# Mixer attention: scores and head outputs issued by head pairs, with a new placement between the projection matmuls and new slot counts

A Trainium2 kernel in Tile, reviewed for correctness before it was run.

## The reference

~~~python
import jax
import jax.numpy as jnp
from jax import lax
import numpy as np
D_MODEL = 1024
BATCH = 1
SEQ = 256
DEPTH = 1
D_MIX = D_MODEL
D_POOL = D_MIX // 2
D_ATTN = D_MIX - D_POOL
POOL_WINDOWS = (2, 4, 8, 16)
N_POOL_GROUPS = len(POOL_WINDOWS)
POOL_GROUP_DIM = D_POOL // N_POOL_GROUPS
HEAD_DIM = 64
N_HEADS = D_ATTN // HEAD_DIM
DILATION_PAIRS = ((128, 1), (512, 4), (2048, 16))
Q_BLOCK = 128
D_PROJ_IN = D_POOL + 3 * D_ATTN
D_FF = 2816
N_MOD = 9
EPS = 1e-6
kernel_name = "hybrid_pool_dilated_attn_macaron_block"
def rmsnorm(x, g):
    xf = x.astype(jnp.float32)
    y = xf * lax.rsqrt(jnp.mean(xf * xf, axis=-1, keepdims=True) + EPS)
    return (y * g.astype(jnp.float32)).astype(x.dtype)
def modulate(n, shift, scale):
    return n * (1 + scale) + shift
def swiglu(n, w_gate, w_up, w_down):
    return (jax.nn.silu(n @ w_gate) * (n @ w_up)) @ w_down
def alibi_slopes(n_heads):
    return jnp.exp2(-8.0 * jnp.arange(1, n_heads + 1, dtype=jnp.float32) / n_heads)
def multiscale_pool(u, w_pool, pool_scale):
    B, S, C = u.shape
    uf = u.astype(jnp.float32)
    cs0 = jnp.pad(jnp.cumsum(uf, axis=1), ((0, 0), (1, 0), (0, 0)))
    t = jnp.arange(S)
    groups = []
    for g, w in enumerate(POOL_WINDOWS):
        sl = slice(g * POOL_GROUP_DIM, (g + 1) * POOL_GROUP_DIM)
        csg = cs0[..., sl]
        lower = jnp.pad(csg[:, :S + 1 - w], ((0, 0), (w - 1, 0), (0, 0)))
        count = jnp.minimum(t + 1, w).astype(jnp.float32)[None, :, None]
        mean = (csg[:, 1:] - lower) / count
        groups.append(mean - uf[..., sl])
    pooled = jnp.stack(groups, axis=2)
    y = jnp.einsum('bsgc,gcd->bsgd', pooled, w_pool.astype(jnp.float32)).reshape(B, S, C)
    return (y * pool_scale.astype(jnp.float32)).astype(u.dtype)
def dilated_attention(q, k, v):
    B, S, H, Dh = q.shape
    n_blk = S // Q_BLOCK
    slopes = alibi_slopes(H)
    scale = Dh ** -0.5
    def block(i):
        t0 = i * Q_BLOCK
        t = t0 + jnp.arange(Q_BLOCK)
        qb = lax.dynamic_slice_in_dim(q, t0, Q_BLOCK, axis=1).astype(jnp.float32) * scale
        mxs, dens, nums = [], [], []
        for window, dil in DILATION_PAIRS:
            dist = dil * jnp.arange(window // dil + 1)
            idx = t[:, None] - dist[None, :]
            valid = idx >= 0
            idx = jnp.maximum(idx, 0)
            kg = jnp.take(k, idx, axis=1).astype(jnp.float32)
            vg = jnp.take(v, idx, axis=1).astype(jnp.float32)
            s = jnp.einsum('bqhd,bqjhd->bqhj', qb, kg)
            s = s - slopes[:, None] * dist.astype(jnp.float32)[None, :]
            s = jnp.where(valid[None, :, None, :], s, -jnp.inf)
            mx = jnp.max(s, axis=-1)
            p = jnp.exp(s - mx[..., None])
            dens.append(jnp.sum(p, axis=-1))
            nums.append(jnp.einsum('bqhj,bqjhd->bqhd', p, vg))
            mxs.append(mx)
        m_all = jnp.stack(mxs)
        w_r = jnp.exp(m_all - jnp.max(m_all, axis=0))
        num = sum(w_r[r][..., None] * nums[r] for r in range(len(DILATION_PAIRS)))
        den = sum(w_r[r] * dens[r] for r in range(len(DILATION_PAIRS)))
        return (num / den[..., None]).astype(q.dtype)
    out = lax.map(block, jnp.arange(n_blk))
    return jnp.moveaxis(out, 0, 1).reshape(B, S, H, Dh)
def hybrid_mixer(n, w_in, w_pool, pool_scale, w_out):
    B, S, _ = n.shape
    z = n @ w_in
    u, q, k, v = jnp.split(z, [D_POOL, D_POOL + D_ATTN, D_POOL + 2 * D_ATTN], axis=-1)
    y_pool = multiscale_pool(u, w_pool, pool_scale)
    hs = (B, S, N_HEADS, HEAD_DIM)
    y_attn = dilated_attention(q.reshape(hs), k.reshape(hs), v.reshape(hs)).reshape(B, S, D_ATTN)
    return jnp.concatenate([y_pool, y_attn], axis=-1) @ w_out
def setup_inputs(seed: int = 0) -> dict:
    key = jax.random.key(seed)
    ks = jax.random.split(key, 20)
    f32 = jnp.float32
    L, D = DEPTH, D_MODEL
    def nrm(k, shape, fan_in, mult=1.0):
        return jax.random.normal(k, shape, f32) * (mult * fan_in ** -0.5)
    def gain(k, shape):
        return 1.0 + 0.05 * jax.random.normal(k, shape, f32)
    return {
        "x": jax.random.normal(ks[0], (BATCH, SEQ, D), f32),
        "c": jax.random.normal(ks[1], (BATCH, D), f32),
        "w_ada": nrm(ks[2], (L, D, N_MOD * D), D, 0.5),
        "b_ada": 0.02 * jax.random.normal(ks[3], (L, N_MOD * D), f32),
        "g_ffn1": gain(ks[4], (L, D)),
        "w1_gate": nrm(ks[5], (L, D, D_FF), D),
        "w1_up": nrm(ks[6], (L, D, D_FF), D),
        "w1_down": nrm(ks[7], (L, D_FF, D), D_FF),
        "g_mix": gain(ks[8], (L, D)),
        "w_in": nrm(ks[9], (L, D, D_PROJ_IN), D),
        "w_pool": nrm(ks[10], (L, N_POOL_GROUPS, POOL_GROUP_DIM, POOL_GROUP_DIM), POOL_GROUP_DIM),
        "pool_scale": gain(ks[11], (L, D_POOL)),
        "w_out": nrm(ks[12], (L, D_MIX, D), D_MIX),
        "g_ffn2": gain(ks[13], (L, D)),
        "w2_gate": nrm(ks[14], (L, D, D_FF), D),
        "w2_up": nrm(ks[15], (L, D, D_FF), D),
        "w2_down": nrm(ks[16], (L, D_FF, D), D_FF),
        "g_final": gain(ks[17], (D,)),
    }
def reference(x, c, w_ada, b_ada, g_ffn1, w1_gate, w1_up, w1_down, g_mix, w_in, w_pool,
              pool_scale, w_out, g_ffn2, w2_gate, w2_up, w2_down, g_final):
    h = x
    for l in range(DEPTH):
        mod = (jax.nn.silu(c) @ w_ada[l] + b_ada[l])[:, None, :]
        sh1, sc1, gt1, sh2, sc2, gt2, sh3, sc3, gt3 = jnp.split(mod, N_MOD, axis=-1)
        n = modulate(rmsnorm(h, g_ffn1[l]), sh1, sc1)
        h = h + 0.5 * gt1 * swiglu(n, w1_gate[l], w1_up[l], w1_down[l])
        n = modulate(rmsnorm(h, g_mix[l]), sh2, sc2)
        h = h + gt2 * hybrid_mixer(n, w_in[l], w_pool[l], pool_scale[l], w_out[l])
        n = modulate(rmsnorm(h, g_ffn2[l]), sh3, sc3)
        h = h + 0.5 * gt3 * swiglu(n, w2_gate[l], w2_up[l], w2_down[l])
    return rmsnorm(h, g_final)
_drawn_inputs = setup_inputs
def setup_inputs(seed=0):
    import zlib
    import numpy as np
    out = dict(_drawn_inputs(seed))
    spreads = {}
    factors = {'b_ada': 2.884, 'g_ffn1': 7.643, 'g_mix': 5.079, 'pool_scale': 5.448, 'g_ffn2': 7.552}
    for name, (base, spread) in spreads.items():
        noise = np.random.default_rng([zlib.crc32(name.encode()), seed]).standard_normal(out[name].shape)
        drawn = base * np.exp(spread * noise) if base else spread * noise
        out[name] = jnp.asarray(drawn.astype(out[name].dtype))
    for name, factor in factors.items():
        out[name] = (out[name] * factor).astype(out[name].dtype)
    return out
~~~

## The kernel before

This version passed the check below.

~~~python
from contextlib import ExitStack, contextmanager
import numpy as np
import concourse.bass as bass
import concourse.tile as tile
from concourse import mybir
from concourse.bass import ts
from concourse.masks import make_identity
from concourse._compat import with_exitstack
F32 = mybir.dt.float32
F32R = mybir.dt.float32r
AF = mybir.ActivationFunctionType
ALU = mybir.AluOpType
P = 128
S = 256
NT = S // P
D = 1024
KD = D // P
DFF = 2816
NCH = DFF // 256
NMOD = 9
HEADS = 8
DH = 64
WINDOWS = (2, 4, 8, 16)
EPS = 1e-6
SH1, SC1, GT1, SH2, SC2, GT2, SH3, SC3, GT3 = range(NMOD)
LEAD = 4
HOLD = 4
AHEAD = 5
URGENT = 400
TURN = 3
TURN1 = 3
TURN2 = 3
AFTER1 = 3
T2 = 3
WOUT = (2, 0, 1, 3)
ADA = -60
EARLY = 0
FIRST = (0, 1, 4, 5, 2, 3)
WF1 = (1, 22)
WMIX = (4, 12)
WLEAD = (0, 4)
RAW = 4
SPIN = (4, 8, 8, 5)
PARTS = 11
PAD = 336
def lead_set(f, j):
    return (0, 1, 2, 3) if f == 1 or j < KD // 2 else (0, 1, 4, 5)
def plan():
    def pairs(m):
        return [("ada", (m * KD + 2 * i, m * KD + 2 * i + 1)) for i in range(KD // 2)]
    def both(sc, sh):
        return [("ada", (sc * KD + j, sh * KD + j)) for j in range(KD)]
    def ffn(f, first):
        units = []
        for ci in range(first, NCH):
            units += [("gu", (f, ci, 0)), ("gu", (f, ci, 1))]
            if 0 < ci < NCH - HOLD + 1:
                units.append(("down", (f, ci - 1)))
        return units + [("down", (f, ci)) for ci in range(NCH - HOLD, NCH)]
    def weave(main, extra, start, stop):
        out, done = [], 0
        for i, u in enumerate(main):
            out.append(u)
            upto = min(max(i + 1 - start, 0), stop - start) * len(extra) // (stop - start)
            out += extra[done:upto]
            done = max(done, upto)
        return out
    order = []
    first, third = both(SC1, SH1), both(SC3, SH3)
    for j in range(KD):
        if j == KD // 2:
            order += [("gu", (0, ci, 0)) for ci in (4, 5)]
        order += [first[j], ("lead", (0, j))]
    f1 = [("gu", (0, ci, 1)) for ci in (2, 3)] + [("down", (0, ci)) for ci in FIRST[:-1]]
    f1 += [u if u != ("down", (0, 5)) else ("down", (0, FIRST[-1])) for u in ffn(0, 6)]
    order += weave(f1, pairs(GT1) + both(SC2, SH2) + pairs(GT2)[:EARLY], *WF1)
    mix = [("win", (ci, h)) for ci in (1, 2, 3, 0) for h in range(2)] + [("wout", i) for i in WOUT]
    order += weave(mix, pairs(GT2)[EARLY:] + third[:KD // 2], *WMIX)
    order += weave([("lead", (1, j)) for j in range(KD)], third[KD // 2:], *WLEAD)
    f2 = ffn(1, LEAD)
    f2 = f2[:2] + [("down", (1, ci)) for ci in range(LEAD - 1)] + f2[2:]
    order += weave(f2, pairs(GT3), 8, len(f2) - 8)
    return order
def pack(inp):
    def f(name):
        return np.asarray(inp[name])
    adaT = f("w_ada")[0].T.reshape(NMOD * KD, P, D)
    gu, down = [], []
    for i in (1, 2):
        g = f(f"w{i}_gate")[0].reshape(KD, P, NCH, 256)
        u = f(f"w{i}_up")[0].reshape(KD, P, NCH, 256)
        gu.append(np.stack([g, u], axis=3))
        down.append(f(f"w{i}_down")[0].reshape(NCH, 2, P, D))
    win = f("w_in")[0].reshape(2, 4, P, 4, 512)
    wout = f("w_out")[0].reshape(4, 2, P, D)
    order = plan()
    w = np.empty((len(order), P, 2048), np.float32)
    for i, (kind, a) in enumerate(order):
        if kind == "ada":
            w[i].reshape(P, 2, D)[:] = adaT[list(a)].transpose(1, 0, 2)
        elif kind == "lead":
            w[i].reshape(P, LEAD, 2, 256)[:] = gu[a[0]][a[1], :, list(lead_set(*a))].transpose(1, 0, 2, 3)
        elif kind == "gu":
            w[i].reshape(P, 4, 2, 256)[:] = gu[a[0]][4 * a[2]:4 * a[2] + 4, :, a[1]].transpose(1, 0, 2, 3)
        elif kind == "down":
            w[i].reshape(P, 2, D)[:] = down[a[0]][a[1]].transpose(1, 0, 2)
        elif kind == "win":
            w[i].reshape(P, 4, 512)[:] = win[a[1], :, :, a[0]].transpose(1, 0, 2)
        else:
            w[i].reshape(P, 2, D)[:] = wout[a].transpose(1, 0, 2)
    vec = np.concatenate([
        f("b_ada")[0].reshape(NMOD * KD, P).T,
        f("g_ffn1")[0].reshape(KD, P).T,
        f("g_mix")[0].reshape(KD, P).T,
        f("g_ffn2")[0].reshape(KD, P).T,
        f("pool_scale")[0].reshape(4, P).T,
    ], axis=1)
    x = f("x")[0].reshape(NT, P, D).transpose(1, 0, 2).reshape(P, NT * D)
    wpool = f("w_pool")[0].transpose(1, 0, 2).reshape(P, 4 * P)
    return {
        "w": w, "vec": np.ascontiguousarray(vec), "x": np.ascontiguousarray(x),
        "c": np.ascontiguousarray(f("c")), "gf": np.ascontiguousarray(f("g_final")).reshape(1, D),
        "wpool": np.ascontiguousarray(wpool), "band": band(), "bias": bias_table(),
    }
def band():
    t = np.arange(S)
    out = np.zeros((P, 4, 2 * P + 16), np.float32)
    for g, win in enumerate(WINDOWS):
        cnt = np.minimum(t + 1, win).astype(np.float64)
        d = t[None, :] - t[:, None]
        b = np.where((d >= 0) & (d < win), 1.0 / cnt[None, :], 0.0) - (d == 0)
        out[:, g, :P + 16] = b[:P, :P + 16]
        out[:, g, P + 16:] = b[P:, P:]
    return out
def bias_table():
    d = P + np.arange(P)[:, None] - np.arange(S)[None, :]
    cnt = (d <= 128).astype(int) + (d % 4 == 0) + (d % 16 == 0)
    ok = (d >= 0) & (cnt > 0)
    out = np.empty((P, HEADS, S), np.float32)
    for h in range(HEADS):
        slope = 2.0 ** -(8.0 * (h + 1) / HEADS)
        out[:, h] = np.where(ok, slope * d - np.log(np.maximum(cnt, 1)), 1e30)
    return out.reshape(P, HEADS * S)
@with_exitstack
def block_kernel(ctx, tc, w, vec, x, c, gf, wpool, bandd, biasd, out):
    nc = tc.nc
    order = plan()
    const = ctx.enter_context(tc.tile_pool(name="const", bufs=1))
    tiny = ctx.enter_context(tc.tile_pool(name="tiny", bufs=2))
    lay = ctx.enter_context(tc.tile_pool(name="lay", bufs=1))
    rawp = ctx.enter_context(tc.tile_pool(name="rawp", bufs=RAW))
    hip = ctx.enter_context(tc.tile_pool(name="hip", bufs=PARTS))
    lop = ctx.enter_context(tc.tile_pool(name="lop", bufs=PARTS))
    npool = ctx.enter_context(tc.tile_pool(name="npool", bufs=3))
    work = ctx.enter_context(tc.tile_pool(name="work", bufs=2))
    dram = ctx.enter_context(tc.tile_pool(name="dram", bufs=1, space=bass.MemoryType.DRAM))
    accp = ctx.enter_context(tc.tile_pool(name="accp", bufs=4, space=bass.MemoryType.PSUM))
    psp = ctx.enter_context(tc.tile_pool(name="psp", bufs=4, space=bass.MemoryType.PSUM))
    mm = nc.tensor.matmul
    urgent = lambda: tc.high_priority(offset=URGENT)
    ffn1_pool = tc.tile_pool(name="ffn1", bufs=1, reuse_waits="tile")
    fp = [ffn1_pool.__enter__()]
    h = const.tile([P, NT * D], F32, name="h")
    cb = const.tile([P, D], F32, name="cb")
    ident = const.tile([P, P], F32, name="ident")
    lay.tile([P, PAD // 4], F32, name="lay")
    crow = work.tile([P, D], F32, name="crow", tag="gt", bufs=1)[0:1, :]
    vecs = const.tile([P, vec.shape[1]], F32, name="vecs")
    nc.sync.dma_start(h[:, 0:D], x[:, 0:D])
    nc.scalar.dma_start(crow, c)
    nc.sync.dma_start(h[:, D:2 * D], x[:, D:2 * D])
    nc.scalar.dma_start(vecs, vec)
    G1, PS = NMOD * KD, NMOD * KD + 3 * KD
    mod = const.tile([P, NMOD * KD], F32, name="mod")
    acol = const.tile([P, 3 * KD], F32, name="acol")
    make_identity(nc, ident)
    gains = const.tile([P, 3 * KD], F32, name="gains")
    mhalf = const.tile([P, 1], F32, name="mhalf")
    nc.gpsimd.memset(mhalf, -0.5)
    deps = const.tile([P, 1], F32, name="deps")
    nc.gpsimd.memset(deps, D * EPS)
    ones = work.tile([KD, P], F32, name="ones", tag="gs", bufs=1)[0:1, :]
    nc.vector.memset(ones, 1.0)
    pos = [0]
    ready = {}
    bulk = []
    queues = {}
    casts = {}
    done_mod = set()
    place = {u: i for i, u in enumerate(order)}
    def order_dep(late, early, reason):
        tc.add_manual_dep(late, early.name, mybir.DependencyInfo(
            mybir.DependencyClass.NoSync, mybir.DependencyReason.DATA), reason=reason)
    @contextmanager
    def in_order():
        traced = nc.cur_bb.bb.instructions
        done, last = len(traced), {}
        yield last
        for i in traced[done:]:
            if i.engine in last:
                order_dep(i, last[i.engine][1], "in order")
            last[i.engine] = (last.get(i.engine, (i,))[0], i)
    def line_up(*groups):
        for (_, early), (late, _) in zip(groups, groups[1:]):
            order_dep(late, early, "line up")
    def halves_of(units, e):
        return [(casts[u, s][e],) * 2 for u in units for s in range(2)]
    def behind(cast, unit, kind):
        units, first = queues.get(cast.ins.engine, ((1e9, 1e9), None))
        if unit >= units[kind]:
            order_dep(cast.ins, first, "casts later")
    def casts_after(firsts, units):
        for f in firsts:
            queues[f.engine] = (units, f)
        for cast in bulk:
            if any(cast[0].ins.engine == f.engine for f in firsts):
                behind(*cast)
    def note(cast, unit, kind):
        bulk.append((cast, unit, kind))
        behind(cast, unit, kind)
    def fetch():
        i = pos[0]
        pos[0] += 1
        kind, a = order[i]
        raw = rawp.tile([P, 2048], F32, name=f"raw{i}", tag="raw")
        nc.sync.dma_start(raw, w[i])
        if kind == "ada":
            with tc.high_priority(offset=ADA if i >= 2 * KD else 0):
                for s, m in enumerate(a):
                    r = raw[:, ts(s, D)]
                    note(nc.vector.tensor_tensor_reduce(
                        r, r, cb, 1.0, vecs[:, m:m + 1], ALU.mult, ALU.add, mod[:, m:m + 1]), i, 1)
                    done_mod.add(m)
            return
        his, los = [], []
        for s in range(2):
            hi = hip.tile([P, 1024], F32R, name=f"hi{i}_{s}", tag="hi")
            lo = lop.tile([P, 1024], F32R, name=f"lo{i}_{s}", tag="lo")
            n = 1024 // (2 if i in (1, 2 * KD - 1) else 1)
            for o in range(0, 1024, n):
                src = raw[:, s * 1024 + o:s * 1024 + o + n]
                note(nc.scalar.copy(hi[:, o:o + n], src), i + s / 2, 0)
                note(nc.vector.tensor_tensor(lo[:, o:o + n], src, hi[:, o:o + n].bitcast(F32), ALU.subtract), i + s / 2, 0)
                casts[order[i], s] = bulk[-2][0].ins, bulk[-1][0].ins
            his.append(hi)
            los.append(lo)
        ready[(kind, a)] = (his, los)
    def cols(halves, i):
        return halves[i // 2][:, ts(i % 2, 512)]
    def want(kind, a):
        i = place[(kind, a)]
        n = sum(1 for k, _ in order[i + 1:pos[0]] if k != "ada") if pos[0] > i else -1
        while pos[0] < len(order) and n < AHEAD:
            n += order[pos[0]][0] != "ada"
            fetch()
        return ready[(kind, a)]
    def split(hi_ap, lo_ap, src):
        nc.scalar.copy(hi_ap, src)
        nc.vector.tensor_tensor(lo_ap, src, hi_ap.bitcast(F32), ALU.subtract)
    def turn(src, name):
        pt = psp.tile([P, 4, P], F32, name=name, tag="ps")
        for i in range(4):
            nc.tensor.transpose(pt[:, i, :], src[:, ts(i, P)], ident)
        return pt
    def new_n(tag):
        return (npool.tile([P, KD, P], F32R, name=f"nh{tag}", tag="nh"),
                npool.tile([P, KD, P], F32R, name=f"nl{tag}", tag="nl"))
    chain = {}
    def norm_rows(t, tag, accs, g, units):
        ss = None
        for b in range(2):
            tmp = work.tile([P, 512], F32, name=f"res{tag}{b}", tag="t2", bufs=T2)
            nc.vector.tensor_tensor(tmp, accs[b], g[:, ts(b, 512)], ALU.mult)
            hs = h[:, t * D + b * 512:t * D + b * 512 + 512]
            nc.vector.tensor_tensor(hs, hs, tmp, ALU.add)
            v = tiny.tile([P, 1], F32, name=f"v{tag}{b}", tag="v")
            nc.vector.tensor_tensor_reduce(tmp, hs, hs, 1.0, D * EPS if ss is None else ss, ALU.mult, ALU.add, v)
            ss = v
        r = tiny.tile([P, 1], F32, name=f"r{tag}", tag="r")
        nc.gpsimd.tensor_tensor(r, ss, mhalf, ALU.pow)
        xs = [work.tile([P, 512], F32, name=f"xs{tag}{b}", tag="t2", bufs=T2) for b in range(2)]
        rows = [nc.scalar.activation(xs[0], h[:, t * D:t * D + 512], AF.Copy, scale=r),
                nc.vector.tensor_scalar(xs[1], h[:, t * D + 512:t * D + D], r, None, ALU.mult)]
        casts_after([i.ins for i in rows], units)
        chain[tag, "rows"] = [(i.ins, i.ins) for i in rows]
        return xs
    def norm_mod(xs, which, shm, tag, t=None, xT=None):
        nh, nl = new_n(tag)
        with urgent(), in_order() as last:
            for b in range(2):
                pt = turn(xs[b], f"xt{tag}{b}")
                if xT is not None and b == 1:
                    nc.scalar.copy(xT[:, :, ts(t, P)], pt)
                    continue
                n32 = work.tile([P, 4, P], F32, name=f"n32{tag}{b}", tag="t2", bufs=T2)
                for i in range(4):
                    j = 4 * b + i
                    a, s = acol[:, which * KD + j:which * KD + j + 1], mod[:, shm * KD + j:shm * KD + j + 1]
                    nc.scalar.activation(nh[:, j, :], pt[:, i, :], AF.Identity, bias=s, scale=a)
                    nc.scalar.activation(n32[:, i, :], pt[:, i, :], AF.Identity, bias=s, scale=a)
                    if i % 2:
                        nc.vector.tensor_tensor(nl[:, j - 1:j + 1, :], n32[:, i - 1:i + 1, :],
                                                nh[:, j - 1:j + 1, :].bitcast(F32), ALU.subtract)
        chain[tag, "mod"] = [last[nc.scalar.engine], last[nc.vector.engine]]
        return nh, nl
    def scale_cols(which, scm, lo=0, hi=KD):
        assert all(m * KD + j in done_mod for j in range(lo, hi) for m in (scm, scm - 1))
        nc.vector.scalar_tensor_tensor(
            acol[:, which * KD + lo:which * KD + hi], mod[:, scm * KD + lo:scm * KD + hi], 1.0,
            gains[:, which * KD + lo:which * KD + hi], ALU.add, ALU.mult)
    def gate_rows(gtm, factor):
        assert all(gtm * KD + j in done_mod for j in range(KD))
        pt = psp.tile([KD, P], F32, name=f"gp{gtm}", tag="ps")
        nc.tensor.transpose(pt, mod[:, ts(gtm, KD)], ident)
        sb = work.tile([KD, P], F32, name=f"gs{gtm}", tag="gs", bufs=1)
        nc.scalar.activation(sb, pt, AF.Copy, scale=factor)
        d = dram.tile([KD, P], F32, name=f"gd{gtm}", tag=f"gd{gtm}")
        nc.scalar.dma_start(d, sb)
        g = work.tile([P, D], F32, name=f"gt{gtm}", tag="gt", bufs=1)
        nc.scalar.dma_start(g, d.rearrange("(o a) b -> o (a b)", o=1).to_broadcast([P, D]))
        return g
    def gemm(ps, nh, nl, k, whi, wlo, first, last):
        mm(ps, nh[:, k, :], whi, start=first, stop=False)
        mm(ps, nl[:, k, :], whi, start=False, stop=False)
        mm(ps, nh[:, k, :], wlo, start=False, stop=last)
    def ffn_chunk(f, ci, n, t, between={}):
        ps = psp.tile([P, 512], F32, name=f"gu{f}_{ci}_{t}", tag="ps")
        for hf in range(2):
            hi, lo = want("gu", (f, ci, hf))
            for k in range(4):
                if 4 * hf + k in between:
                    between[4 * hf + k]()
                gemm(ps, n[t][0], n[t][1], 4 * hf + k, cols(hi, k), cols(lo, k),
                     hf == 0 and k == 0, hf == 1 and k == 3)
        return ps
    def swiglu(f, ci, t, ps, pr=None):
        with urgent():
            sg = fp[0].tile([P, 256], F32, name=f"sg{f}_{ci}_{t}", tag="sg", bufs=2)
            nc.scalar.activation(sg, ps[:, 0:256], AF.Silu)
            if pr is None:
                pr = fp[0].tile([P, 256], F32, name=f"pr{f}_{ci}_{t}", tag="pr", bufs=4)
            nc.vector.tensor_tensor(pr, sg, ps[:, 256:512], ALU.mult)
        return pr
    def hidden_t(f, ci, t, pr):
        pt = psp.tile([P, 2, P], F32, name=f"ht{f}_{ci}_{t}", tag="ps")
        for i in range(2):
            nc.tensor.transpose(pt[:, i, :], pr[:, ts(i, P)], ident)
        hh = fp[0].tile([P, 2, P], F32R, name=f"hh{f}_{ci}_{t}", tag="hh", bufs=8)
        hl = fp[0].tile([P, 2, P], F32R, name=f"hl{f}_{ci}_{t}", tag="hl", bufs=8)
        with urgent():
            split(hh, hl, pt)
        return hh, hl
    def down(f, ci, t, hid, accs, banks=(0, 1)):
        hi, lo = want("down", (f, ci))
        hh, hl = hid
        for k in range(2):
            first, last = ci == 0 and k == 0, ci == NCH - 1 and k == 1
            for (a, ww, st, sp) in ((hh, hi, first, False), (hl, hi, False, False), (hh, lo, False, last)):
                for b in banks:
                    mm(accs[b], a[:, k, :], cols(ww, 2 * k + b), start=st, stop=sp)
    def new_acc(tag):
        return [[accp.tile([P, 512], F32, name=f"acc{tag}{t}{b}", tag="acc") for b in range(2)] for t in range(NT)]
    def lead_mod(which, scm, j, src, n):
        want("lead", (which // 2, j))
        with urgent():
            scale_cols(which, scm, j, j + 1)
            a, sh = acol[:, which * KD + j:which * KD + j + 1], mod[:, (scm - 1) * KD + j:(scm - 1) * KD + j + 1]
            n32 = work.tile([P, S], F32, name=f"n32l{which}{j}", tag="t2", bufs=T2)
            for t in range(NT):
                nc.scalar.activation(n[t][0][:, j, :], src[:, ts(t, P)], AF.Identity, bias=sh, scale=a)
            ends = [nc.scalar.activation(n32, src, AF.Identity, bias=sh, scale=a)]
            for t in range(NT):
                ends.append(nc.vector.tensor_tensor(n[t][1][:, j, :], n32[:, ts(t, P)], n[t][0][:, j, :].bitcast(F32),
                                                    ALU.subtract))
            if which == 0:
                u = place["lead", (0, j)]
                casts_after([i.ins for i in ends], (u + 0.5, u + 1))
    def lead_step(f, j, n, items, banks, tt=range(NT)):
        hi, lo = want("lead", (f, j))
        passes = ((0, hi), (1, hi), (0, lo))
        end = KD - 1 if f == 1 else KD // 2 - 1
        if j % (end + 1) < end:
            steps = [(p, ci, t) for p in range(3) for ci in items for t in tt]
        else:
            steps = [(p, ci, t) for ci in items for t in tt for p in range(3)]
        for p, ci, t in steps:
            a, ww = passes[p]
            last = j == KD - 1 or (ci, j) in ((2, end), (3, end))
            mm(banks[ci][t], n[t][a][:, j, :], cols(ww, lead_set(f, j).index(ci)), start=j == 0 and p == 0,
               stop=last and p == 2)
    def lead_out(f, banks, chunks):
        prl = [fp[0].tile([P, 4, 256], F32, name=f"prl{f}{b}", tag="prl", bufs=2) for b in range(2)]
        return {ci: [swiglu(f, ci, t, banks[ci][t], prl[i // 2][:, 2 * (i % 2) + t, :]) for t in range(NT)]
                for i, ci in enumerate(chunks)}
    def ffn_rest(f, ci0, n, prev, pci, accs, finish, gate):
        hid = {}
        for ci in range(ci0, NCH):
            ps0 = ffn_chunk(f, ci, n, 0)
            pr0 = swiglu(f, ci, 0, ps0)
            hid[pci] = [hidden_t(f, pci, t, prev[t]) for t in range(NT)]
            ps1 = ffn_chunk(f, ci, n, 1)
            pr1 = swiglu(f, ci, 1, ps1)
            if pci < NCH - HOLD:
                for t in range(NT):
                    down(f, pci, t, hid[pci][t], accs[t])
            prev, pci = [pr0, pr1], ci
            if ci == NCH - 2:
                gate()
        last = range(NCH - HOLD, NCH)
        for ci in last[:-1]:
            down(f, ci, 0, hid[ci][0], accs[0])
        hid[NCH - 1] = [hidden_t(f, NCH - 1, t, prev[t]) for t in range(NT)]
        down(f, NCH - 1, 0, hid[NCH - 1][0], accs[0])
        after = finish(0)
        for banks in ((0, 1),) if f == 0 else ((0,), (1,)):
            for ci in last:
                if after and ci == last[TURN]:
                    after()
                down(f, ci, 1, hid[ci][1], accs[1], banks)
    spin_ps = accp.tile([P, 2 * P], F32, name="spin", tag="acc")
    spin_in = ident.bitcast(mybir.dt.bfloat16)
    def spin(n):
        for _ in range(n):
            mm(spin_ps, spin_in[:, 0:P], spin_in, start=True, stop=True)
    def x_rows(t, b):
        return nc.scalar.activation(xs[t][:, ts(b, 512)], h[:, t * D + b * 512:t * D + b * 512 + 512], AF.Copy, scale=rs[t])
    def x_keep(t, b, pt):
        nc.scalar.copy(xT[b][:, :, ts(t, P)], pt)
    raw = [rawp.tile([P, 2048], F32, name=f"raw{i}", tag="raw") for i in range(2)]
    for r, ww in zip(raw, (w[0], w[1])):
        for s in range(2):
            nc.sync.dma_start(r[:, ts(s, D)], ww[:, ts(s, D)])
    pos[0] = 2
    his = [hip.tile([P, 1024], F32R, name=f"hi1_{s}", tag="hi") for s in range(2)]
    los = [lop.tile([P, 1024], F32R, name=f"lo1_{s}", tag="lo") for s in range(2)]
    ready[order[1]] = (his, los)
    xT = [fp[0].tile([P, 4, S], F32, name=f"xT{b}", tag="prl", bufs=2) for b in range(2)]
    xs, rs, turned = [], [], []
    n1 = [new_n(f"a{t}") for t in range(NT)]
    with in_order() as last:
        spin(SPIN[0])
        for b in range(2):
            pc = psp.tile([P, 512], F32, name=f"pc{b}", tag="ps")
            mm(pc, ones, crow[:, ts(b, 512)], start=True, stop=True)
            nc.scalar.activation(cb[:, ts(b, 512)], pc, AF.Silu)
        for t in range(NT):
            spin(SPIN[1 + t])
            xs.append(hip.tile([P, D], F32, name=f"xs{t}", tag="hi"))
            v = tiny.tile([P, 1], F32, name=f"vx{t}", tag="v")
            ht = h[:, ts(t, D)]
            nc.vector.tensor_tensor_reduce(xs[t], ht, ht, 1.0, D * EPS, ALU.mult, ALU.add, v)
            rs.append(tiny.tile([P, 1], F32, name=f"rx{t}", tag="r"))
            nc.gpsimd.tensor_tensor(rs[t], v, mhalf, ALU.pow)
            x_rows(t, 0)
            turned.append(turn(xs[t][:, 0:512], f"xt{t}0"))
        spin(SPIN[3])
        nc.vector.tensor_scalar(gains, vecs[:, G1:PS], float(D) ** 0.5, None, ALU.mult)
        for s, m in enumerate(order[0][1]):
            r = raw[0][:, ts(s, D)]
            nc.vector.tensor_tensor_reduce(r, r, cb, 1.0, vecs[:, m:m + 1], ALU.mult, ALU.add, mod[:, m:m + 1])
            done_mod.add(m)
        scale_cols(0, SC1, 0, 1)
        a, sh = acol[:, 0:1], mod[:, SH1 * KD:SH1 * KD + 1]
        n32 = work.tile([P, S], F32, name="n32l00", tag="t2", bufs=T2)
        for q in range(4):
            src = raw[1][:, ts(q, 512)]
            hi, lo = his[q // 2][:, ts(q % 2, 512)], los[q // 2][:, ts(q % 2, 512)]
            if q == 0:
                nc.vector.tensor_copy(hi, src)
                for t in range(NT):
                    nc.scalar.activation(n1[t][0][:, 0, :], turned[t][:, 0, :], AF.Identity, bias=sh, scale=a)
                    nc.vector.tensor_scalar(n32[:, ts(t, P)], turned[t][:, 0, :], a, sh, ALU.mult, ALU.add)
                for t in range(NT):
                    nc.vector.tensor_tensor(n1[t][1][:, 0, :], n32[:, ts(t, P)], n1[t][0][:, 0, :].bitcast(F32),
                                            ALU.subtract)
            else:
                nc.scalar.copy(hi, src)
                if q < 3:
                    x_keep(q - 1, 0, turned[q - 1])
            nc.vector.tensor_tensor(lo, src, hi.bitcast(F32), ALU.subtract)
    casts_after([last[e][1] for e in last if e in (nc.scalar.engine, nc.vector.engine)], (2, 2))
    nm = {}
    lead = {ci: [(psp if ci > 1 else accp).tile([P, 512], F32, name=f"ld{t}{ci}", tag="ps" if ci > 1 else "acc")
                 for t in range(NT)] for ci in range(LEAD)}
    for j in range(KD // 2):
        if j:
            lead_mod(0, SC1, j, xT[0][:, j, :], n1)
        lead_step(0, j, n1, (2, 3, 0, 1) if j else range(LEAD), lead)
        if j == 1:
            for t in range(NT):
                note(x_rows(t, 1), 4, 0)
    part = {}
    for ci in (2, 3):
        for t in range(NT):
            part[ci, t] = fp[0].tile([P, 512], F32, name=f"part{ci}{t}", tag="part", bufs=4)
            with urgent():
                nc.scalar.copy(part[ci, t], lead[ci][t])
    for ci in (4, 5):
        x_keep(ci - 4, 1, turn(xs[ci - 4][:, 512:D], f"xt{ci - 4}1"))
        lead[ci] = [psp.tile([P, 512], F32, name=f"ld{t}{ci}", tag="ps") for t in range(NT)]
        hi, lo = want("gu", (0, ci, 0))
        for t in range(NT):
            for k in range(KD // 2):
                gemm(lead[ci][t], n1[t][0], n1[t][1], k, cols(hi, k), cols(lo, k), k == 0, False)
    for j in range(KD // 2, KD):
        lead_mod(0, SC1, j, xT[1][:, j - KD // 2, :], n1)
        lead_step(0, j, n1, (4, 5, 0, 1), lead)
    prs = lead_out(0, lead, (4, 5, 0, 1))
    def second_half(ci, t):
        ps = psp.tile([P, 512], F32, name=f"sh{t}{ci}", tag="ps")
        hi, lo = want("gu", (0, ci, 1))
        for k in range(KD // 2):
            gemm(ps, n1[t][0], n1[t][1], KD // 2 + k, cols(hi, k), cols(lo, k), k == 0, k == KD // 2 - 1)
        pt = part[ci, t]
        with urgent():
            nc.vector.tensor_tensor(pt, pt, ps, ALU.add)
        return swiglu(0, ci, t, pt, pt[:, 0:256])
    def hids(ci):
        return [hidden_t(0, ci, t, prs[ci][t]) for t in range(NT)]
    def both_down(ci, hid):
        for t in range(NT):
            down(0, ci, t, hid[t], nm["acc"][t])
    def finish1(t):
        with urgent():
            if t == 0:
                scale_cols(1, SC2)
            xs = norm_rows(t, f"b{t}", nm["acc"][t], nm["g"],
                           (place["win", (1, 1)] + 0.5 if t == 0 else place["win", (3, 0)], place["win", (1, 0)] + 1))
        def after():
            nm[t] = norm_mod(xs, 1, SH2, f"b{t}")
            if t == 1:
                r0, m0, r1, m1 = [chain[f"b{u}", kind] for u in range(NT) for kind in ("rows", "mod")]
                soon = [halves_of([("win", (1, 1)), ("win", (2, 0))], e)[1:] for e in range(2)]
                late = [halves_of([("win", (2, 1))], e) for e in range(2)]
                line_up(r0[0], *soon[0], m0[0], *late[0], r1[0], m1[0])
                line_up(r0[1], *soon[1], m0[1])
                line_up(r1[1], *late[1], m1[1])
        return after
    prs[2] = [second_half(2, t) for t in range(NT)]
    h0 = hids(0)
    prs[3] = [second_half(3, 0)]
    h1 = hids(1)
    prs[3].append(second_half(3, 1))
    nm["acc"] = new_acc("f0")
    both_down(0, h0)
    h4 = hids(4)
    both_down(1, h1)
    h5 = hids(5)
    both_down(4, h4)
    h2 = hids(2)
    both_down(5, h5)
    both_down(2, h2)
    ffn_rest(0, 6, n1, prs[3], 3, nm["acc"], finish1, lambda: nm.update(g=gate_rows(GT1, 0.5)))
    ffn1_pool.__exit__(None, None, None)
    mix_pool = tc.tile_pool(name="mix", bufs=1, reuse_waits="tile")
    xp = mix_pool.__enter__()
    def zchunk(ci, t, scale=1.0, between={}):
        ps = accp.tile([P, 512], F32, name=f"zp{ci}{t}", tag="acc")
        for hf in range(2):
            hi, lo = want("win", (ci, hf))
            for k in range(4):
                if 4 * hf + k in between:
                    between[4 * hf + k]()
                gemm(ps, nm[t][0], nm[t][1], 4 * hf + k, cols(hi, k), cols(lo, k),
                     hf == 0 and k == 0, hf == 1 and k == 3)
        z = xp.tile([P, 512], F32, name=f"z{ci}{t}", tag="z", bufs=4)
        with urgent():
            nc.scalar.activation(z, ps, AF.Copy, scale=scale)
        return z
    qT = xp.tile([P, 4, S], F32, name="qT")
    kT = xp.tile([P, 4, S], F32, name="kT")
    probs = {}
    def scores(hd):
        hp, o = hd // 2, (hd % 2) * DH
        ps = psp.tile([P, 384], F32, name=f"sc{hd}", tag="ps")
        mm(ps[:, 0:P], qT[o:o + DH, hp, 0:P], kT[o:o + DH, hp, 0:P], start=True, stop=True)
        mm(ps[:, P:3 * P], qT[o:o + DH, hp, P:S], kT[o:o + DH, hp, :], start=True, stop=True)
        with urgent():
            if hd % 2 == 0:
                scores.bias = xp.tile([P, 2 * S], F32, name=f"bias{hd}", tag="bias", bufs=4)
                nc.scalar.dma_start(scores.bias, biasd[:, hd * S:hd * S + 2 * S])
            bias = scores.bias[:, ts(hd % 2, S)]
            p = xp.tile([P, 384], F32, name=f"p{hd}", tag="p", bufs=3)
            mx = tiny.tile([P, 2], F32, name=f"mx{hd}", tag="mx", bufs=4)
            den = tiny.tile([P, 2], F32, name=f"den{hd}", tag="den", bufs=4)
            rec = tiny.tile([P, 2], F32, name=f"rec{hd}", tag="rec", bufs=4)
            for t, sl in ((0, slice(0, P)), (1, slice(P, 3 * P))):
                nc.vector.tensor_tensor_reduce(p[:, sl], ps[:, sl], bias[:, P:S] if t == 0 else bias, 1.0, 3e38,
                                               ALU.add, ALU.min, mx[:, t:t + 1])
                nc.scalar.activation(p[:, sl], p[:, sl], AF.Exp, bias=mx[:, t:t + 1], scale=-1.0,
                                     accum_out=den[:, t:t + 1])
            nc.vector.reciprocal(rec, den)
            for t, sl in ((0, slice(0, P)), (1, slice(P, 3 * P))):
                nc.vector.tensor_scalar(p[:, sl], p[:, sl], rec[:, t:t + 1], None, ALU.mult)
        probs[hd] = p
    def heads_out(hp, v, y):
        pts = []
        for hd in (2 * hp, 2 * hp + 1):
            pt = psp.tile([P, 3, P], F32, name=f"pt{hd}", tag="ps")
            for i in range(3):
                nc.tensor.transpose(pt[:, i, :], probs[hd][:, ts(i, P)], ident)
            sb = xp.tile([P, 384], F32, name=f"pts{hd}", tag="pts", bufs=2)
            with urgent():
                nc.scalar.copy(sb, pt.rearrange("p a b -> p (a b)"))
            pts.append(sb)
        ps = psp.tile([P, S], F32, name=f"yt{hp}", tag="ps")
        for e in range(2):
            hd = 2 * hp + e
            o = slice(e * DH, e * DH + DH)
            mm(ps[o, :], v[0][:, ts(hd, DH)], pts[e][:, 0:S], start=True, stop=False)
            mm(ps[o, P:S], v[1][:, ts(hd, DH)], pts[e][:, S:384], start=False, stop=True)
        with urgent():
            for t in range(NT):
                split(y[t][0][:, 4 + hp, :], y[t][1][:, 4 + hp, :], ps[:, ts(t, P)])
    def pool_group(g, u, y):
        bands = xp.tile([P, 2 * P + 16], F32, name=f"bands{g}", tag="bands", bufs=4)
        nc.scalar.dma_start(bands, bandd[:, g])
        wp = xp.tile([P, P], F32, name=f"wp{g}", tag="wp", bufs=4)
        nc.scalar.dma_start(wp, wpool[:, ts(g, P)])
        ps = psp.tile([P, S], F32, name=f"po{g}", tag="ps")
        mm(ps[:, 0:P], u[0][:, ts(g, P)], bands[:, 0:P], start=True, stop=True)
        mm(ps[:, P:S], u[1][:, ts(g, P)], bands[:, P + 16:], start=True, stop=False)
        mm(ps[:, P:P + 16], u[0][:, ts(g, P)], bands[:, P:P + 16], start=False, stop=True)
        pl = xp.tile([P, S], F32, name=f"pl{g}", tag="pl", bufs=1)
        with urgent():
            nc.scalar.copy(pl, ps)
        p2 = psp.tile([P, S], F32, name=f"pw{g}", tag="ps")
        mm(p2, wp, pl, start=True, stop=True)
        with urgent():
            sc = vecs[:, PS + g:PS + g + 1]
            for t in range(NT):
                yh, yl = y[t]
                nc.scalar.activation(yh[:, g, :], p2[:, ts(t, P)], AF.Copy, scale=sc)
                nc.vector.scalar_tensor_tensor(yl[:, g, :], p2[:, ts(t, P)], sc, yh[:, g, :].bitcast(F32),
                                               ALU.mult, ALU.subtract)
    after = finish1(1)
    QS = -DH ** -0.5
    y = [new_n(f"y{t}") for t in range(NT)]
    z = {}
    def turn_heads(name, dst, t):
        def go():
            pt = turn(z[name], f"t{name}")
            with urgent():
                nc.scalar.copy(dst[:, :, ts(t, P)], pt)
        return go
    z["q0"] = zchunk(1, 0, QS)
    z["k0"] = zchunk(2, 0, 1.0, {AFTER1: after, 5: turn_heads("q0", qT, 0)})
    z["q1"] = zchunk(1, 1, QS, {3: turn_heads("k0", kT, 0)})
    z["k1"] = zchunk(2, 1, 1.0, {3: turn_heads("q1", qT, 1)})
    sc = [lambda hd=hd: scores(hd) for hd in range(HEADS)]
    ho = [lambda hp=hp: heads_out(hp, (z["v0"], z["v1"]), y) for hp in range(HEADS // 2)]
    z["v0"] = zchunk(3, 0, 1.0, {3: turn_heads("k1", kT, 1), 6: sc[0], 7: sc[1]})
    z["v1"] = zchunk(3, 1, 1.0, {1: sc[2]})
    z["u0"] = zchunk(0, 0, 1.0, {1: ho[0], 3: sc[3], 4: sc[4], 7: ho[1]})
    sc[5]()
    z["u1"] = zchunk(0, 1, 1.0, {1: sc[6], 3: ho[2], 4: sc[7], 6: lambda: nm.update(g2=gate_rows(GT2, 1.0))})
    for g in range(4):
        pool_group(g, (z["u0"], z["u1"]), y)
    ho[3]()
    mix_pool.__exit__(None, None, None)
    ffn2_pool = tc.tile_pool(name="ffn2", bufs=1, reuse_waits="tile")
    fp[0] = ffn2_pool.__enter__()
    acc2 = new_acc("m")
    xT3 = fp[0].tile([P, 4, S], F32, name="xT3", tag="prl", bufs=2)
    def wout(t, banks, after=None):
        for n, i in enumerate(WOUT):
            if after and n == TURN1:
                after()
            hi, lo = want("wout", i)
            yh, yl = y[t]
            for kk in range(2):
                k = 2 * i + kk
                for (a, ww, st, sp) in ((yh, hi, n + kk == 0, False), (yl, hi, False, False),
                                        (yh, lo, False, n == 3 and kk == 1)):
                    for b in banks:
                        mm(acc2[t][b], a[:, k, :], cols(ww, 2 * kk + b), start=st, stop=sp)
    n3 = {}
    def finish2(t):
        with urgent():
            if t == 0:
                scale_cols(2, SC3, 0, KD // 2)
            xs = norm_rows(t, f"c{t}", acc2[t], nm["g2"],
                           (place["lead", (1, 1)] + 0.5, place["lead", (1, 2)]) if t == 0 else
                           (place["lead", (1, 4)], place["lead", (1, 2)]))
        def after():
            n3[t] = norm_mod(xs, 2, SH3, f"c{t}", t, xT3)
            if t == 1:
                r0, m0, r1, m1 = [chain[f"c{u}", kind] for u in range(NT) for kind in ("rows", "mod")]
                soon = [halves_of([("lead", (1, 1)), ("lead", (1, 2))], e)[1:] for e in range(2)]
                late = [halves_of([("lead", (1, 3))], e) for e in range(2)]
                line_up(r0[0], *soon[0], m0[0], *late[0], r1[0], m1[0])
                line_up(r0[1], *soon[1], m0[1])
                line_up(r1[1], *late[1], m1[1])
        return after
    wout(0, (0, 1))
    after = finish2(0)
    wout(1, (0, 1), after)
    after = finish2(1)
    lead = [[None] * NT for ci in range(LEAD)]
    for t in range(NT):
        for ci in range(LEAD):
            lead[ci][t] = (psp if ci > 1 else accp).tile([P, 512], F32, name=f"le{t}{ci}", tag="ps" if ci > 1 else "acc")
        for j in range(KD // 2):
            if t == 0 and j == TURN2:
                after()
            lead_step(1, j, n3, range(LEAD), lead, (t,))
    for j in range(KD // 2, KD):
        lead_mod(2, SC3, j, xT3[:, j - KD // 2, :], n3)
        lead_step(1, j, n3, (2, 3, 0, 1), lead)
    gfb = fp[0].tile([P, D], F32, name="gfb")
    nc.scalar.dma_start(gfb, gf.to_broadcast([P, D]))
    nc.scalar.mul(gfb, gfb, float(D) ** 0.5)
    def finish3(t):
        with urgent():
            o = fp[0].tile([P, D], F32, name=f"o{t}", tag="prl", bufs=2)
            ss = tiny.tile([P, 4], F32, name=f"sso{t}", tag="sso", bufs=1)
            ht, g = h[:, ts(t, D)], nm["g3"]
            for part in (((0, 512),), ((512, 768), (768, D))):
                acc_b = nm["acc"][t][part[0][0] // 512]
                for a, b in part:
                    nc.vector.tensor_tensor(o[:, a:b], acc_b[:, a % 512:(b - 1) % 512 + 1], g[:, a:b], ALU.mult)
                for a, b in part:
                    nc.vector.tensor_tensor(ht[:, a:b], ht[:, a:b], o[:, a:b], ALU.add)
                for a, b in part:
                    sq = work.tile([P, 512], F32, name=f"sqo{t}{a}", tag="t2", bufs=T2)
                    n = (0, 512, 768).index(a)
                    nc.scalar.activation(sq[:, 0:b - a], ht[:, a:b], AF.Square, accum_out=ss[:, n:n + 1])
                    if n == 0:
                        nc.gpsimd.tensor_tensor(ss[:, 0:1], ss[:, 0:1], deps, ALU.add)
                for a, b in part:
                    nc.vector.tensor_tensor(o[:, a:b], ht[:, a:b], gfb[:, a:b], ALU.mult)
            v = tiny.tile([P, 1], F32, name=f"vo{t}", tag="v")
            nc.vector.tensor_scalar(v, ss[:, 1:2], ss[:, 2:3], ss[:, 0:1], ALU.add, ALU.add)
            r = tiny.tile([P, 1], F32, name=f"ro{t}", tag="r")
            nc.gpsimd.tensor_tensor(r, v, mhalf, ALU.pow)
            for a, b in ((0, 320), (320, 640)):
                nc.vector.tensor_scalar(o[:, a:b], o[:, a:b], r, None, ALU.mult)
                nc.sync.dma_start(out[t * P:(t + 1) * P, a:b], o[:, a:b])
            nc.scalar.activation(o[:, 640:D], o[:, 640:D], AF.Copy, scale=r)
            nc.scalar.dma_start(out[t * P:(t + 1) * P, 640:D], o[:, 640:D])
    prs = lead_out(1, lead, (2, 3, 0, 1))
    ps0 = ffn_chunk(1, LEAD, n3, 0)
    pr0 = swiglu(1, LEAD, 0, ps0)
    hid = [[hidden_t(1, ci, t, prs[ci][t]) for t in range(NT)] for ci in range(2)]
    ps1 = ffn_chunk(1, LEAD, n3, 1)
    pr1 = swiglu(1, LEAD, 1, ps1)
    nm["acc"] = new_acc("f1")
    for ci in range(LEAD):
        if ci > 1:
            hid.append([hidden_t(1, ci, t, prs[ci][t]) for t in range(NT)])
        for t in range(NT):
            down(1, ci, t, hid[ci][t], nm["acc"][t])
    ffn_rest(1, LEAD + 1, n3, [pr0, pr1], LEAD, nm["acc"], finish3, lambda: nm.update(g3=gate_rows(GT3, 0.5)))
    finish3(1)
    ffn2_pool.__exit__(None, None, None)
_INS = ["w", "vec", "x", "c", "gf", "wpool", "band", "bias"]
_OUTS = [((S, D), "float32")]
def kernel(**inputs):
    import concourse.bacc as _bacc
    from concourse.bass_utils import run_bass_kernel_spmd as _run
    packed = pack(inputs)
    nc = _bacc.Bacc("TRN2", target_bir_lowering=False, num_devices=1)
    arrays, args = {}, []
    for name in _INS:
        a = np.ascontiguousarray(packed[name])
        arrays[f"in_{name}_dram"] = a
        args.append(nc.dram_tensor(f"in_{name}_dram", a.shape, mybir.dt.from_np(a.dtype), kind="ExternalInput").ap())
    for i, (shape, dtype) in enumerate(_OUTS):
        dt = mybir.dt.from_np(np.dtype(dtype))
        args.append(nc.dram_tensor(f"out_{i}_dram", shape, dt, kind="ExternalOutput").ap())
    with tile.TileContext(nc) as tc:
        block_kernel(tc, *args)
    r = _run(nc, [arrays], core_ids=[0])
    return np.asarray(r.results[0]["out_0_dram"]).reshape(1, S, D)
~~~

## The change

The attention scores of two heads that share a 128-partition block of `qT` and `kT` are now computed together. Their matmuls alternate between partitions 0-63 and 64-127, so neighbouring TensorE instructions use different row groups and can overlap. The value matmuls of a pair alternate in the same way between two column groups of one PSUM bank. One bias load serves each pair, `p` gets four slots so that two pairs can be alive, and the four pair steps are placed anew among the projection chunks.

~~~diff
--- before.py
+++ after.py
@@ -569,31 +569,33 @@
         return z
     qT = xp.tile([P, 4, S], F32, name="qT")
     kT = xp.tile([P, 4, S], F32, name="kT")
     probs = {}
-    def scores(hd):
-        hp, o = hd // 2, (hd % 2) * DH
-        ps = psp.tile([P, 384], F32, name=f"sc{hd}", tag="ps")
-        mm(ps[:, 0:P], qT[o:o + DH, hp, 0:P], kT[o:o + DH, hp, 0:P], start=True, stop=True)
-        mm(ps[:, P:3 * P], qT[o:o + DH, hp, P:S], kT[o:o + DH, hp, :], start=True, stop=True)
-        with urgent():
-            if hd % 2 == 0:
-                scores.bias = xp.tile([P, 2 * S], F32, name=f"bias{hd}", tag="bias", bufs=4)
-                nc.scalar.dma_start(scores.bias, biasd[:, hd * S:hd * S + 2 * S])
-            bias = scores.bias[:, ts(hd % 2, S)]
-            p = xp.tile([P, 384], F32, name=f"p{hd}", tag="p", bufs=3)
-            mx = tiny.tile([P, 2], F32, name=f"mx{hd}", tag="mx", bufs=4)
-            den = tiny.tile([P, 2], F32, name=f"den{hd}", tag="den", bufs=4)
-            rec = tiny.tile([P, 2], F32, name=f"rec{hd}", tag="rec", bufs=4)
-            for t, sl in ((0, slice(0, P)), (1, slice(P, 3 * P))):
-                nc.vector.tensor_tensor_reduce(p[:, sl], ps[:, sl], bias[:, P:S] if t == 0 else bias, 1.0, 3e38,
-                                               ALU.add, ALU.min, mx[:, t:t + 1])
-                nc.scalar.activation(p[:, sl], p[:, sl], AF.Exp, bias=mx[:, t:t + 1], scale=-1.0,
-                                     accum_out=den[:, t:t + 1])
-            nc.vector.reciprocal(rec, den)
-            for t, sl in ((0, slice(0, P)), (1, slice(P, 3 * P))):
-                nc.vector.tensor_scalar(p[:, sl], p[:, sl], rec[:, t:t + 1], None, ALU.mult)
-        probs[hd] = p
+    def scores(hp):
+        pss = [psp.tile([P, 384], F32, name=f"sc{2 * hp + e}", tag="ps") for e in range(2)]
+        for q, cs, ks in ((slice(0, P), slice(0, P), slice(0, P)), (slice(P, S), slice(P, 3 * P), slice(0, S))):
+            for e in range(2):
+                o = slice(e * DH, e * DH + DH)
+                mm(pss[e][:, cs], qT[o, hp, q], kT[o, hp, ks], start=True, stop=True)
+        both = xp.tile([P, 2 * S], F32, name=f"bias{hp}", tag="bias", bufs=3)
+        nc.scalar.dma_start(both, biasd[:, 2 * hp * S:2 * hp * S + 2 * S])
+        for e in range(2):
+            hd = 2 * hp + e
+            with urgent():
+                ps, bias = pss[e], both[:, ts(e, S)]
+                p = xp.tile([P, 384], F32, name=f"p{hd}", tag="p", bufs=4)
+                mx = tiny.tile([P, 2], F32, name=f"mx{hd}", tag="mx", bufs=4)
+                den = tiny.tile([P, 2], F32, name=f"den{hd}", tag="den", bufs=4)
+                rec = tiny.tile([P, 2], F32, name=f"rec{hd}", tag="rec", bufs=4)
+                for t, sl in ((0, slice(0, P)), (1, slice(P, 3 * P))):
+                    nc.vector.tensor_tensor_reduce(p[:, sl], ps[:, sl], bias[:, P:S] if t == 0 else bias, 1.0, 3e38,
+                                                   ALU.add, ALU.min, mx[:, t:t + 1])
+                    nc.scalar.activation(p[:, sl], p[:, sl], AF.Exp, bias=mx[:, t:t + 1], scale=-1.0,
+                                         accum_out=den[:, t:t + 1])
+                nc.vector.reciprocal(rec, den)
+                for t, sl in ((0, slice(0, P)), (1, slice(P, 3 * P))):
+                    nc.vector.tensor_scalar(p[:, sl], p[:, sl], rec[:, t:t + 1], None, ALU.mult)
+            probs[hd] = p
     def heads_out(hp, v, y):
         pts = []
         for hd in (2 * hp, 2 * hp + 1):
             pt = psp.tile([P, 3, P], F32, name=f"pt{hd}", tag="ps")
@@ -603,13 +605,11 @@
             with urgent():
                 nc.scalar.copy(sb, pt.rearrange("p a b -> p (a b)"))
             pts.append(sb)
         ps = psp.tile([P, S], F32, name=f"yt{hp}", tag="ps")
-        for e in range(2):
-            hd = 2 * hp + e
-            o = slice(e * DH, e * DH + DH)
-            mm(ps[o, :], v[0][:, ts(hd, DH)], pts[e][:, 0:S], start=True, stop=False)
-            mm(ps[o, P:S], v[1][:, ts(hd, DH)], pts[e][:, S:384], start=False, stop=True)
+        for t, cs, qs in ((0, slice(0, S), slice(0, S)), (1, slice(P, S), slice(S, 384))):
+            for e in range(2):
+                mm(ps[e * DH:e * DH + DH, cs], v[t][:, ts(2 * hp + e, DH)], pts[e][:, qs], start=t == 0, stop=t == 1)
         with urgent():
             for t in range(NT):
                 split(y[t][0][:, 4 + hp, :], y[t][1][:, 4 + hp, :], ps[:, ts(t, P)])
     def pool_group(g, u, y):
@@ -646,15 +646,14 @@
     z["q0"] = zchunk(1, 0, QS)
     z["k0"] = zchunk(2, 0, 1.0, {AFTER1: after, 5: turn_heads("q0", qT, 0)})
     z["q1"] = zchunk(1, 1, QS, {3: turn_heads("k0", kT, 0)})
     z["k1"] = zchunk(2, 1, 1.0, {3: turn_heads("q1", qT, 1)})
-    sc = [lambda hd=hd: scores(hd) for hd in range(HEADS)]
+    sc = [lambda hp=hp: scores(hp) for hp in range(HEADS // 2)]
     ho = [lambda hp=hp: heads_out(hp, (z["v0"], z["v1"]), y) for hp in range(HEADS // 2)]
-    z["v0"] = zchunk(3, 0, 1.0, {3: turn_heads("k1", kT, 1), 6: sc[0], 7: sc[1]})
-    z["v1"] = zchunk(3, 1, 1.0, {1: sc[2]})
-    z["u0"] = zchunk(0, 0, 1.0, {1: ho[0], 3: sc[3], 4: sc[4], 7: ho[1]})
-    sc[5]()
-    z["u1"] = zchunk(0, 1, 1.0, {1: sc[6], 3: ho[2], 4: sc[7], 6: lambda: nm.update(g2=gate_rows(GT2, 1.0))})
+    z["v0"] = zchunk(3, 0, 1.0, {3: turn_heads("k1", kT, 1), 6: sc[0]})
+    z["v1"] = zchunk(3, 1, 1.0, {2: sc[1]})
+    z["u0"] = zchunk(0, 0, 1.0, {1: ho[0], 3: sc[2], 7: ho[1]})
+    z["u1"] = zchunk(0, 1, 1.0, {1: sc[3], 3: ho[2], 6: lambda: nm.update(g2=gate_rows(GT2, 1.0))})
     for g in range(4):
         pool_group(g, (z["u0"], z["u1"]), y)
     ho[3]()
     mix_pool.__exit__(None, None, None)
~~~

## The check

The check is the build for the chip, then a run in the instruction-level simulator with its race detector on. The run must end, and the outputs must be finite and agree with the reference within bounds. The ways it can end:

A. it passes
B. a data race: two accesses to the same memory (SBUF, PSUM or DRAM) that nothing orders, a PSUM bank conflict among them
C. a semaphore race: a wait that different increments can meet, or an increment or clear that is not ordered with a wait and can change what the wait sees
D. deadlock or hang: instructions wait on each other for ever, whether the build finds the cycle, the simulator stops, or the run times out
E. NaN or inf turns up in an output or on the way
F. wrong values: finite, but they differ from the reference by more than the check allows
G. a read of memory that was never written or still holds another tile's data, or an access out of bounds
H. the build refuses the kernel: no space, an operand or instruction that the hardware rules do not allow, or a check of the builder such as low-precision accumulation
I. the chip stops the program with an error

## The review, before the run

**Interleaved groups in `yt` (least trusted).** The order is now e0 t0, e1 t0, e0 t1, e1 t1, all in one bank. Both t=0 matmuls have `start=t == 0`, so e1's start comes while e0's group is open.
- e0 writes `ps[0:64]`, quadrants 0 and 1. e1 writes `ps[64:128]`, quadrants 2 and 3.
- The Trainium skill's PSUM page says a starting matmul clears written-bits over the bank only in the quadrants it writes, and that groups in different quadrants are independent. M=64 needs no rounding, so e1's start leaves e0's bits alone and e0 t1 still adds on columns P:S.
- A simulator that cleared the bank on all partitions, or refused two open groups per bank, would break this. No code in the version before had such a pair open.

Columns, operands and flags per head equal the old ones: `cs` 0:S then P:S, and `qs` 0:S then S:384.

**Scores in PSUM.** `pss` is two tiles of 1536 bytes, one bank each. Row tile 0 writes only `pss[0]` and row tile 64 only `pss[1]`, so two row tiles never share a bank. Each bank gets columns 0:128, then 128:384, both with start and stop. The second start clears bits and leaves the data. The DVE reduces are traced after all four matmuls, so Tile's bank tracking makes them wait for both writes. All 384 columns are written before being read.

**PSUM slots (`ps`, 4).** There is one real backward wait that holds a `ps` slot in the new placement. `nh` and `nl` have three slots, and `b0`, `b1` and `y0` fill them, so the first write of `y1` in `ho[0]` must wait until `u0` has finished reading `nm[0]`. `yt0` is therefore held across the rest of `u0`.
- At position 3, `sc4` and `sc5` make three held. Their reduces need `p4` and `p5`, freed by the `pt0` and `pt1` transposes that are already issued, so both banks come back.
- At position 7, `pt2` and `pt3` come and go, then `yt1` is held as well. Two of four are held when the last `gemm` of `u0` runs and frees `nm[0]`.
- `sc[3]` comes in `u1`, after that. No cycle. The old placement of `ho[0]` and `ho[1]` had the same wait.

**`p` slots (4).** sc0 takes p0 and p1, and sc1 takes p2 and p3. ho0 frees two before sc2, and ho1 frees two before sc3. The maximum alive is four.

**`bias` slots (3).** Four tiles; the fourth waits for the sc0 reduces, issued long before. The DMA left the urgent block, which changes timing only, since the reduces still wait on the tile. The slice `2 * hp * S` is the old `hd * S` for even `hd`, and `ts(e, S)` picks the head.

**`pts`, `mx`, `den`, `rec`.** Counts are unchanged and sufficient. A pair uses two of the four tiny slots.

**Order of producers.** `kT` for t=1 is turned at `v0` position 3, before sc0 at 6. `z["v1"]` exists before ho0. sc1 precedes ho1, sc2 precedes ho2, and sc3 precedes ho3. All four `sc` and all four `ho` entries are called once, and `probs[hd] = p` sits inside the head loop.

**Space.** `bias` goes from 8192 to 6144 bytes and `p` from 4608 to 6144, so the mix pool shrinks by 512 bytes. Its layout moves, but `reuse_waits="tile"` creates the waits against the neighbouring pools. Every FFN1 use that matters is traced earlier, and FFN2 tiles wait only on mixer work that does not need them.

**Manual orderings.** `scores` and `heads_out` never call `want`, so fetch order, cast positions, `casts_after` and `line_up` are as before. The `gate_rows(GT2)` call remains at `u1` position 6.

**Numerics.** The same products are added in the same order per head: t=0 first, then t=1. The softmax instructions are identical.

Chances: A 86%, B 2%, C 1%, D 4%, E 0.5%, F 2%, G 1%, H 3%, I 0.5%.

Forecast: A

## The result

The version passed the check. It also gave the right result on a Trainium2 chip.

## Which parts matter

Each of these was run through the same check:

- the change without its part at lines 607 to 611 (from `for e in range(2):`) of the kernel before: passed the check
- the change without its part at lines 650 to 656 (from `sc = [lambda hd=hd: scores(hd) for hd in range(HEADS)]`) of the kernel before: was refused by the build ("IndexError: index 4 for dimension 1 is out of range [0, 4) for [128, 4, 256]. Note bass does not support negative indexing. /   line 654, in block_kernel: z["u0"] = zchunk(0, 0, 1.0, {1: ho[0], 3: sc[3], 4: sc[4], 7: ho[1]}) /   line 563, in zchunk: between[4 * hf + k]()")

## Why

**Two open groups in one bank.** The new loop in `heads_out` issues e0 t0, e1 t0, e0 t1, e1 t1 into one `yt` bank, with `start=t == 0, stop=t == 1`. The start for e1 comes while e0 still has a matmul to add. What keeps e0's sums is `ps[e * DH:e * DH + DH, cs]`: e0 writes partitions 0-63, e1 writes 64-127, each exactly two quadrants.

The Trainium skill's page "PSUM — Partial Sum Buffer" says that a starting matmul clears written-bits over the bank only in the quadrants it writes, and that groups in different quadrants are independent. So e0 t1 still adds on columns P:S. Had both heads written the same quadrants in different columns, on the chip e1's start would have cleared e0's bits and e0 t1 would have overwritten its partial sum (not run).

The whole change passed with this order, and the change without this part, with the old head-by-head loop, passed as well. The order is therefore legal here but not needed for correctness.

**Row groups in `scores`.** The matmuls alternate between partitions 0-63 and 64-127 of `qT` and `kT`. The same page says that two row tiles must not write one bank at the same time. `pss` holds two tiles, each with its own bank, so e0 and e1 never share one. Inside a bank, both score matmuls start and stop on disjoint columns, and a start clears bits, not data.

**The backward wait.** `nh` has three slots and is first written in the order a0, a1, b0, b1, y0, y1.
- In code order the next slot to come free for y1 is b0's, that of `nm[0]`.
- The waiter is the split of `yt0` for t=1, traced in `ho[0]` at position 1 of `u0`.
- The holder is `nm[0]`, whose last reads are the `gemm` calls at position 7 of `u0`, later in code order.

The wait is satisfied if TensorE can reach those reads. Of four `ps` banks, yt0 holds one and the two score tiles of `sc[2]` make three. Their reduces free both banks once the new p tiles get slots, which the `pt0` and `pt1` transposes release. Then pt2, pt3 and yt1 find room.

This also needs ready work not to be queued behind the stalled split, which is a copy on ScalarE and a subtract on VectorE: the reduces share VectorE with the subtract, and the copies that free the banks of pt2 and pt3 share ScalarE with the copy. The split cannot be placed before its slot exists, and other ready work may be ordered ahead of it.

**Calls and indices.** `sc` now has four entries, each called once, in the order sc0, sc1, ho0, sc2, ho1, sc3, ho2, ho3. Every `probs` entry exists before its reader. The second run decides how tightly definition and calls belong together. With the old list and placement, `scores` received 4 as a pair index at `sc[4]`, and the build refused index 4 of a dimension of 4.

**Slots.** Four `p` slots cover two live pairs. The fourth `bias` tile takes the first one's slot, whose reduces are traced well before. `bias` shrinks by 2048 bytes and `p` grows by 1536, so space is no issue.

The evidence does not settle whether other slot counts or placements would also pass, nor whether the alternation saves time.

## On a chip

The version gave the right result on a Trainium2 chip, so whatever overlap of row groups and of column groups took place did no harm in that run, and the PSUM page's rules for quadrants and tiles agree with it. A simulator pass alone would have left open whether the chip keeps e0's written-bits through e1's start, as the simulator did. Nothing shown tells about repeated runs or the time gained.

## The review in hindsight

The forecast was right. The deciding step was the quadrant count for `yt`: "e1's start leaves e0's bits alone and e0 t1 still adds on columns P:S". It took the one new pair of open groups and closed it with partition ranges from the code.

The slot count around `ho[0]` found the real backward wait and followed the banks through `u0`. One link is missing there. "so both banks come back" counts slots but not engine queues: the stalled y1 split has a copy on ScalarE and a subtract on VectorE, both traced before `sc[2]`. In strict trace order the reduces would stand behind the subtract and the copy out of pt2 behind the ScalarE copy, three banks would stay held, and `ho[1]` would find one bank for pt2 and none for pt3 before the last reads of `nm[0]`. The reordering of ready work closes this, and the review did not say so. Its remark that the old placement had the same wait supports the conclusion but does not replace that step.

## What to carry to other kernels

When matmuls of two accumulation groups are interleaved in one PSUM bank, write down the quadrants each group writes: disjoint quadrants are independent on trn2, while on the chip a second start in a shared quadrant, in different columns, makes the first group's next matmul overwrite its partial sum without an error. When row groups alternate, give each its own bank. When a helper's argument changes meaning, from head to pair for example, check every caller and index range with it; here leaving the callers as they were made the build refuse the kernel.
